# A change to a kernel

A Trainium2 kernel in raw Bass. Each change is traced through the code before it is run; then its result is given, and at the end why.

## The inputs

From the reference program:

~~~python
D_MODEL = 1024
BATCH = 1
SEQ = 1024
DEPTH = 2
DEC_BATCH = 8
DEC_SEQ = 1
PAST_LEN = 4096
PAGE_SIZE = 128
N_EVEN = (DEPTH + 1) // 2
N_ODD = DEPTH // 2
A_HEADS = 4
A_DK = 128
A_DV = 128
A_QK = A_HEADS * A_DK
A_WIDTH = A_HEADS * A_DV
A_CONV_CH = 2 * A_QK + A_WIDTH
CONV_W = 4
DELTA_CHUNK = 64
B_HEADS = 8
B_KV = 2
B_HPG = B_HEADS // B_KV
B_DH = 64
B_WIDTH = B_HEADS * B_DH
N_BRANCH = 3
B_KV_COLS = N_BRANCH * 2 * B_KV * B_DH
CMP_BLK = 32
SEL_BLK = 64
SEL_TOPK = 16
WINDOW = 512
SEL_QBLK = 64
WIN_QBLK = 128
B_SCALE = B_DH ** -0.5
EVEN_SIZES = (A_CONV_CH, A_HEADS, A_HEADS, A_WIDTH, B_WIDTH, B_KV_COLS, B_HEADS * N_BRANCH)
EVEN_IN = A_CONV_CH + 2 * A_HEADS + A_WIDTH + B_WIDTH + B_KV_COLS + B_HEADS * N_BRANCH
C_HEADS = 4
C_DK = 128
C_DV = 256
C_QK = C_HEADS * C_DK
C_WIDTH = C_HEADS * C_DV
C_LOWRANK = 16
GLA_TAU = 16.0
GLA_CHUNK = 16
ODD_SIZES = (C_QK, C_QK, C_WIDTH, C_LOWRANK, C_WIDTH)
ODD_IN = 2 * C_QK + 2 * C_WIDTH + C_LOWRANK
NEG = -1e30
~~~

The reference program's inputs, by name, type and shape:

~~~text
x_prompt: float32 [1, 1024, 1024]
x_sample: float32 [8, 1, 1024]
cache_nsa_kv: float32 [320, 1, 128, 4, 2, 64]
state_nsa_win: float32 [1, 8, 512, 2, 2, 64]
state_delta_conv: float32 [1, 8, 3, 1536]
state_delta_S: float32 [1, 8, 4, 128, 128]
state_gla_S: float32 [1, 8, 4, 128, 256]
page_table: int32 [8, 32]
w_in_even: float32 [1, 1024, 3360]
conv_w_delta: float32 [1, 4, 1536]
delta_A_log: float32 [1, 4]
delta_dt_bias: float32 [1, 4]
delta_norm_g: float32 [1, 128]
w_out_even: float32 [1, 1024, 1024]
w_in_odd: float32 [1, 1024, 3088]
w_gla_gate2: float32 [1, 16, 512]
b_gla_gate2: float32 [1, 512]
gla_norm_g: float32 [1, 256]
w_out_odd: float32 [1, 1024, 1024]
w_ffn_gate: float32 [2, 1024, 2816]
w_ffn_up: float32 [2, 1024, 2816]
w_ffn_down: float32 [2, 2816, 1024]
ln_g: float32 [2, 2, 1024]
ln_b: float32 [2, 2, 1024]
~~~

## The kernel

This version passes the check below. Parts that the changes do not touch are left out, as marked.

~~~python
import math
from contextlib import ExitStack, contextmanager
import numpy as np
import concourse.bass as bass
from concourse import mybir
from concourse.alu_op_type import AluOpType as ALU
ACT = mybir.ActivationFunctionType
F32 = mybir.dt.float32
I32 = mybir.dt.int32
F32R = mybir.dt.float32r
AX = mybir.AxisListType
P = 128
D = 1024
KD = D // P
T = 1024
TT = T // P
NS = 8
N = T + NS
# ... lines 19 to 25 left out
GV = 256
PAGES = 32
PGRP = 4
NG = PAGES // PGRP
Q_A, K_A, V_A, GATE_A, Q_B, K_CMP, V_CMP, K_SEL, V_SEL, K_WIN, V_WIN, SMALL = 0, 4, 8, 12, 16, 20, 21, 22, 23, 24, 25, 26
# ... lines 31 to 78 left out
def twin(nc, name, shape, part=None):
    offset = -(-nc.sbuf_base // 32) * 32
    rounded = list(shape)
    if part:
        offset += part[0] * N * 4
        rounded[1] = part[1] - part[0]
    with nc.sbuf_tensor(name, shape, F32) as tile:
        yield tile, nc.alloc_sbuf_tensor_at(name + "_rounded", rounded, F32R, offset=offset)
class Ring:
    def __init__(self, nc, stack, name, kn, load):
        self.nc, self.name, self.load = nc, name, load
        self.raw, self.lo = stack.enter_context(twin(nc, name + "_w", [P, 2, kn, P]))
        self.hi = stack.enter_context(nc.sbuf_tensor(name + "_w_hi", [P, 2, kn, P], F32R))
# ... lines 92 to 178 left out
def split_weights(pool, r, w_in, w_split, raw, hi, lo, steps, per, first=0):
# ... lines 180 to 188 left out
def project_even_phase(nc, r, name, chunks, load, out, small, ring):
    total = chunks[-1][1]
    flat = out[:].rearrange("p k n -> p (k n)")
    with phase(nc) as ctx:
        raw, hi, lo = ring.raw, ring.hi, ring.lo
# ... lines 194 to 303 left out
        self.ln, self.rows, self.low = ln, rows, low
# ... lines 305 to 309 left out
def chain_phase(nc, r, layer, tag, lay, load_out, reload, odd=None):
    KH = KF // 2
# ... lines 312 to 317 left out
    def at(name, shape, dt, block):
# ... lines 319 to 321 left out
    with phase(nc) as ctx:
        raw, lo = ctx.enter_context(twin(nc, tag + "_w", [P, 3 * KH, P]))
        hi = ctx.enter_context(nc.sbuf_tensor(tag + "_w_hi", [P, 3 * KH, P], F32R))
# ... lines 325 to 689 left out
        def _(act):
# ... lines 691 to 764 left out
            else:
                act.preload_act_table_set("natural_log_exp_and_others")
                for n, (_, rows) in enumerate(tiles):
# ... lines 768 to 773 left out
                    act.activation(row_stat[0:rows, n, 2:3], row_stat[0:rows, n, 1:2], ACT.Ln, bias=r.bias[0:rows, 0:1],
                                   scale=1 / D).then_inc(row_logged, 1)
                    act.wait_ge(row_logged, n + 1)
                    act.activation(row_stat[0:rows, n, 2:3], row_stat[0:rows, n, 2:3], ACT.Exp,
                                   scale=-0.5).then_inc(row_rstd, 1)
        @block.vector
        def _(v):
# ... lines 781 to 788 left out
            def fold(nm, c):
                sums = sums_a if nm is na else sums_b
                sq = nm.rows[:, :, cols(c)]
# ... lines 792 to 802 left out
            def scale(nm, c):
# ... lines 804 to 987 left out
def rows_gates_phase(nc, r):
    S = r.H[:, SMALL, :]
# ... lines 990 to 992 left out
    with phase(nc) as ctx:
        def sb(name, shape):
            return ctx.enter_context(nc.sbuf_tensor("rg_" + name, shape, F32))
        rows_, tail = sb("rows", [P, TT, 512]), sb("conv_tail", [11, 12 * P])
# ... lines 997 to 1018 left out
        def _(sp):
            def keys(s):
# ... lines 1021 to 1060 left out
        def _(pe):
# ... lines 1062 to 1078 left out
            def score(s):
                pe.wait_ge(q_spread, 1)
                pe.wait_ge(kt_kept, s + 1)
                mm = pe.matmul(r.ps[0:R, 6, :], Qs[:, s, :], KT[:, s % 2, :], start=(s == 0), stop=(s == NS - 1))
                mm.then_inc(win_scored, 1)
# ... lines 1084 to 1102 left out
        def _(act):
            def rows(n):
                _, count, cols, dst, _ = units[n]
                act.wait_ge(rows_turned, 2 * n + 1)
                act.copy(dst[0:count, :], r.ps[0:count, n % 2 * 2, :]).then_inc(rows_kept, 1)
            act.preload_act_table_set("natural_log_exp_and_others")
            act.wait_ge(tables_set, 1)
            act.activation(z[B, :], S[B, :], ACT.Exp, scale=-1.0).then_inc(beta_exped, 1)
            act.activation(z[C, :], S[C, :], ACT.Exp, scale=-1.0).then_inc(nsa_exped, 1)
# ... lines 1112 to 1116 left out
            act.activation(az[G, :], az[G, :], ACT.Exp, scale=-1.0).then_inc(abs_exped, 1)
            act.wait_ge(abs_exped, 1)
            act.activation(az[G, :], az[G, :], ACT.Ln, bias=1.0).then_inc(abs_logged, 1)
            for s in range(NS):
                act.wait_ge(k_turned, s + 1)
                if s >= 2:
                    act.wait_ge(win_scored, s - 1)
                act.copy(KT[:, s % 2, :], r.ps[:, 4 + s % 2, :]).then_inc(kt_kept, 1)
# ... lines 1125 to 1128 left out
            act.copy(r.tok[0:NS, 8, :], r.ps[0:NS, 2, 3 * NSMALL:4 * NSMALL]).then_inc(tok_kept, 1)
        @block.vector
        def _(v):
# ... lines 1132 to 1147 left out
            v.tensor_scalar(z[G, :], S[G, :], par[G, 0:1], None, ALU.add).then_inc(z_ready, 1)
# ... lines 1149 to 1160 left out
            v.reciprocal(S[Z, :], z[Z, :]).then_inc(gates_ready, 1)
# ... lines 1162 to 1172 left out
            v.tensor_copy(S[G, T:N], z[G, T:N]).then_inc(g_summed, 1)
            for n in range(7, 11):
                rows(n)
            v.wait_ge(win_scored, NS)
# ... lines 1177 to 1179 left out
def even_core_phase(nc, r):
    flat = r.H[:].rearrange("p k n -> p (k n)")
    ORDER = tuple(range(TT))
    UNITS = [(t, g) for t in ORDER for g in range(2)]
    NU = len(UNITS)
# ... lines 1185 to 1196 left out
    for t, g in UNITS[:NU]:
        first.append(first[-1] + len(sel_groups(t)) + len(win_groups(t)))
    GT = first[-1]
    with phase(nc) as ctx:
        def sb(name, shape, dt=F32):
            return ctx.enter_context(nc.sbuf_tensor("ec_" + name, shape, dt))
        at = [0]
        def room(*shape):
            n = math.prod(shape)
            at[0] += n
            assert at[0] <= KD * N
            out = r.X[:].rearrange("p k n -> p (k n)")[:, at[0] - n:at[0]]
            return out if len(shape) == 1 else out.rearrange("p (a n) -> p a n", a=shape[0])
        Psel, Pwin = (r.H[:, K_CMP:K_CMP + 2, :].rearrange("p k n -> p (k n)")[:, s:e] for s, e in
                      ((0, 1024), (1024, 1664)))
# ... lines 1212 to 1218 stand in the diff
        PTw = [room(6, P), r.H[:, V_WIN, 0:6 * P].rearrange("p (b n) -> p b n", b=6)]
        ntop, den, coef = sb("ntop", [P, 2, 3]), sb("den", [P, 2, 3]), sb("coef", [P, 2, 3])
        KP = [room(PGRP, 384) for _ in range(2)]
        KT = room(2, 512)
        tables = room((SMALL_LEVELS + 1) * 32 + (LEVELS - SMALL_LEVELS) * P)
        n32, nfull = SMALL_LEVELS * 32, (LEVELS - SMALL_LEVELS) * P
        level32 = tables[:, 0:n32].rearrange("p (l n) -> p l n", n=32)
# ... lines 1226 to 1243 stand in the diff
         o_kept, cmp_weighed) = [nc.alloc_semaphore("ec_" + s) for s in
                    ("tables_in", "means_ready", "vcb_turned", "vcb_kept", "q_ready", "sel_scored", "win_scored",
                     "sel_masked", "win_masked", "sel_top", "win_top", "sel_exped", "win_exped", "sel_coef",
                     "win_coef", "sel_scaled", "win_scaled", "turned", "kept", "o_ready", "o_kept",
# ... lines 1248 to 1260 left out
            nc.alloc_semaphore("es_" + s) for s in
            ("q_zero", "q_spread", "k_turned", "kt_kept", "pooled", "mean_kept", "sc_ready", "sc_kept", "sc_stored")]
# ... lines 1263 to 1268 stand in the diff
        s_sel = r.ps[:, 0:2, :].rearrange("p b n -> p (b n)")
        s_win = r.ps[:, 2:4, :].rearrange("p b n -> p (b n)")
        O = s_win[:, 672:672 + P]
# ... lines 1272 to 1279 left out
            return r.ps[:, b, :].rearrange("p (h n) -> p h n", h=4)
        def p_bank(lv):
# ... lines 1282 to 1287 stand in the diff
        @block.sync
        def _(sp):
# ... lines 1290 to 1294 left out
            def load_pages(n):
# ... lines 1296 to 1298 left out
                for j in range(PGRP):
                    at_ = s * PAGES + c * PGRP + j
                    page = sp.value_load(r.pages[0:1, at_:at_ + 1], min_val=0, max_val=n_pool - 1)
                    sp.dma_start(KP[s % 2][:, j, :],
                                 cache[bass.ds(page, 1), :, 0:384].squeeze(0)).then_inc(kp_in[s % 2], 16)
                    sp.dma_start(r.v_packed[s, :, c * PGRP + j, :],
                                 cache[bass.ds(page, 1), :, 384:512].squeeze(0)).then_inc(v_packed[s % 2], 16)
# ... lines 1306 to 1331 left out
            sp.dma_start(r.o_dS_p[0, 0].rearrange("h d e -> d h e"), S[:]).then_inc(stored, 16)
# ... lines 1333 to 1339 left out
        def _(pool):
# ... lines 1341 to 1352 left out
            with pool.Fori(0, TT) as c:
# ... lines 1354 to 1356 left out
                pool.tensor_copy(VT[:], r.H[:, V_A:V_A + 4, cols]).then_inc(v_copied, 1)
# ... lines 1358 to 1360 left out
                pool.tensor_tensor(KTd[:], r.H[:, K_A:K_A + 4, cols], RN[:, 4:8, :], ALU.mult).then_inc(qk_ready, 1)
                pool.wait_ge(decay_ready, c + 1)
                pool.tensor_tensor(DL[:], DL[:], upper4, ALU.mult).then_inc(dl_masked, 1)
                pool.wait_ge(dl_masked, c + 1)
                pool.tensor_tensor(DLB[:], DL[:], BB[:], ALU.mult).then_inc(dlb_ready, 1)
                pool.wait_ge(qk_ready, c + 1)
                pool.tensor_tensor(QG[:], QT[:], EG[:], ALU.mult).then_inc(qg_ready, 1)
# ... lines 1368 to 1370 left out
                pool.tensor_tensor(DT32, ident32, AM32[:, 0], ALU.subtract).then_inc(dt_updated, 1)
# ... lines 1372 to 1381 left out
                pool.wait_ge(tables_in, 128)
                gate = r.H[:, GATE_A:GATE_A + 4, cols]
# ... lines 1384 to 1411 stand in the diff
                    return
                pe.wait_ge(sel_scaled, i * NU + (j + 1))
                pe.wait_ge(kept, i * GT + (first[j] + n + 1))
                for q, b in enumerate(sel_groups(t)[n]):
                    mm = pe.transpose(r.ps[:, 4, q * P:(q + 1) * P], Psel[:, b * P:(b + 1) * P], r.ident[:])
                mm.then_inc(turned, 1)
            def turn_win(i, j, n):
# ... lines 1419 to 1421 left out
                lo = max(0, t - 4)
                pe.wait_ge(win_scaled, i * NU + (j + 1))
                pe.wait_ge(kept, i * GT + (first[j] + len(sel_groups(t)) + n + 1))
                for q, b in enumerate(win_groups(t)[n]):
                    src = Pcmp[:] if b is None else Pwin[:, (b - lo) * P:(b - lo + 1) * P]
# ... lines 1427 to 1473 left out
            def each32(b, lhs, rhs):
                pe.sem_inc(ordered, 1)
                for h in H4:
                    for g in range(4):
                        at_ = slice(32 * g, 32 * g + 32)
                        mm = pe.matmul(bank32(b)[at_, h, :], lhs[at_, h, :], rhs[at_, h, :], start=True, stop=True)
                return mm
            def delta(c, k):
                if k == 0:
# ... lines 1483 to 1485 left out
                    pe.matmul(r.ps[:, 7, :], r.ones[:], SQ[:, 4:8, :], start=True, stop=True).then_inc(sums_ready, 1)
# ... lines 1487 to 1503 left out
                elif k == 3:
# ... lines 1505 to 1507 left out
                    each(7, KTd, QT).then_inc(kk_ready, 1)
# ... lines 1509 to 1539 left out
                elif k == 18:
# ... lines 1541 to 1547 left out
                    for h in H4:
                        pe.matmul(bank(6)[:, h, :], S[:, h, :], QG[:, h, :], start=(h == 0), stop=False,
                                  skip_group_check=True)
                elif k == 19:
                    pe.wait_ge(vn_ready, c + 1)
                    for h in H4:
                        mm = pe.matmul(bank(6)[:, h, :], VN[:, h, :], QK[:, h, :], start=False, stop=True,
                                       skip_group_check=True)
                    mm.then_inc(od_ready, 1)
                    each(7, KE, VN).then_inc(ds_ready, 1)
                elif k == 20:
                    pe.wait_ge(o_squared, c + 1)
                    pe.wait_ge(s_ready, c + 2)
                    pe.matmul(r.ps[:, 7, :], r.ones[:], OS, start=True, stop=True).then_inc(o_summed, 1)
            pe.wait_ge(means_ready, 2)
            pe.transpose(r.ps[0:32, 6, 0:P], vcbT[:], r.ident[:]).then_inc(vcb_turned, 1)
            pe.wait_ge(vcb_kept, 1)
            pe.wait_ge(q_spread, 1)
            pe.wait_ge(tables_in, 128)
            pe.sem_inc(turned, 1)
# ... lines 1568 to 1574 stand in the diff
                    for u in range(HALF):
                        j = half * HALF + u
                        if u % 2 == 0:
# ... lines 1578 to 1599 left out
        def _(act):
            act.preload_act_table_set("natural_log_exp_and_others")
            def exp_sel(i, j):
# ... lines 1603 to 1606 left out
                act.wait_ge(sel_top, i * NU + (j + 1))
                act.activation(Psel[:, 0:hi], s_sel[:, 0:hi], ACT.Exp, bias=ntop[:, s, 1:2],
                               accum_out=den[:, s, 1:2]).then_inc(sel_exped, 1)
            def exp_win(i, j):
# ... lines 1611 to 1613 left out
                act.wait_ge(win_top, i * NU + (j + 1))
# ... lines 1615 to 1618 left out
            def keep(i, j, n):
# ... lines 1620 to 1622 left out
                dst, at_ = (PTs[g], 4 * n) if n < n_sel else (PTw[g], 4 * (n - n_sel))
# ... lines 1624 to 1634 left out
            def pages_kept(c, s):
                act.wait_ge(k_turned, c * NS + (s + 1))
                act.copy(KT[:, s % 2, :], r.ps[:, 5, :]).then_inc(kt_kept, 1)
            def begin(c):
                act.wait_ge(ws_ready, c + 1)
                act.wait_ge(tables_in, 128)
                act.activation(SQ[:], r.H[:, Q_A:Q_A + 8, bass.ds(c * P, P)], ACT.Square).then_inc(squared, 1)
# ... lines 1642 to 1651 left out
            def delta(c, k):
                if k == 0:
                    act.wait_ge(sums_ready, c + 1)
                    act.activation(RN[:, 0:4, :], bank(6), ACT.Ln, bias=eps128[:, 0:1])
                    act.activation(RN[:, 4:8, :], bank(7), ACT.Ln, bias=r.bias[:, 1:2]).then_inc(logged, 1)
                    act.wait_ge(logged, c + 1)
                    act.activation(RN[:], RN[:], ACT.Exp, scale=-0.5).then_inc(rn_ready, 1)
                elif k == 1:
                    act.wait_ge(decay_in, c + 1)
                    act.activation(DL[:], DL[:], ACT.Exp)
                    act.activation(EG[:], GB[:], ACT.Exp)
                    act.activation(e4[:], tk[:, 4:12], ACT.Exp).then_inc(decay_ready, 1)
                elif 5 <= k <= 16 and k % 2:
                    lv = (k - 3) // 2
                    act.wait_ge(p_ready, c * LEVELS + (lv + 1))
                    if lv < SMALL_LEVELS:
                        act.copy(PS32, bank32(p_bank(lv))).then_inc(p_kept, 1)
                    else:
                        act.copy(PS[:], bank(p_bank(lv))).then_inc(p_kept, 1)
                elif k == 17:
                    act.wait_ge(uw_ready, c + 2)
                    act.activation(WT, bank(6), ACT.Copy, scale=-1.0).then_inc(wt_kept, 1)
                elif k == 19:
                    act.wait_ge(od_ready, c + 1)
                    act.activation(OS, bank(6), ACT.Square).then_inc(o_squared, 1)
                elif k == 20:
                    act.wait_ge(o_summed, c + 1)
# ... lines 1679 to 1684 stand in the diff
            act.wait_ge(tables_in, 128)
            exp_sel(0, 0)
            with act.Fori(0, TT // 2) as i:
                for half in range(2):
                    c = i * 2 + half
                    for u in range(HALF):
                        j = half * HALF + u
                        if u == 0:
                            begin(c)
                        if u % 2 == 0:
# ... lines 1695 to 1700 stand in the diff
                        if u == 1:
                            values_scaled(c)
                        if u % 2:
# ... lines 1704 to 1710 left out
                            delta(c, step(3 * u + 2))
                        pages_kept(c, u)
                        if u == 0:
# ... lines 1714 to 1719 stand in the diff
            v.memset(Pcmp[:], 0.0)
            v.tensor_reduce(kcb[:], r.H[:, K_CMP, 0:T].rearrange("p (c j) -> p c j", j=32), AX.X, ALU.add)
# ... lines 1722 to 1730 stand in the diff
                    mm = v.tensor_copy(Q32[64 * g:64 * g + 64, :, h + 4 * g], r.H[64 * g:64 * g + 64, Q_B + h, T:N])
            mm.then_inc(q_spread, 1)
            v.wait_ge(vcb_turned, 1)
# ... lines 1734 to 1739 left out
            v.sem_inc(win_scored, 1)
            v.sem_inc(sc_stored, 16)
            for u in range(2):
# ... lines 1743 to 1760 stand in the diff
                v.wait_ge(sel_scored, i * NU + (j + 1))
                v.tensor_tensor(s_sel[:, hi - P:hi], s_sel[:, hi - P:hi], causal[:], ALU.add).then_inc(sel_masked, 1)
                v.wait_ge(sel_masked, i * NU + (j + 1))
                v.tensor_reduce(ntop[:, s, 1:2], s_sel[:, 0:hi], AX.X, ALU.max, negate=True).then_inc(sel_top, 1)
            def max_win(i, j):
                t, g = UNITS[j]
                lo, hi = spans(t)
                s, w = j % 2, hi - lo
                v.wait_ge(win_scored, i * NU + (j + 2))
                v.tensor_tensor(s_win[:, w - P:w], s_win[:, w - P:w], causal[:], ALU.add)
                if t >= 4:
                    v.tensor_tensor(s_win[:, 0:P], s_win[:, 0:P], oldest[:], ALU.add)
                v.tensor_tensor(s_win[:, 640:672], s_win[:, 640:672], cmp_add[:, t, :], ALU.add).then_inc(win_masked, 1)
                v.wait_ge(win_masked, i * NU + (j + 1))
                v.tensor_reduce(ntop[:, s, 0:1], s_win[:, 640:672], AX.X, ALU.max, negate=True)
                v.tensor_reduce(ntop[:, s, 2:3], s_win[:, 0:w], AX.X, ALU.max, negate=True).then_inc(win_top, 1)
            def weigh_sel(i, j):
                t, g = UNITS[j]
                s, hi, pos = j % 2, spans(t)[1], j // 2
                v.wait_ge(sel_exped, i * NU + (j + 2))
                v.reciprocal(coef[:, s, 1:2], den[:, s, 1:2]).then_inc(sel_coef, 1)
                v.wait_ge(sel_coef, i * NU + (j + 1))
                v.tensor_scalar(Psel[:, 0:hi], Psel[:, 0:hi], coef[:, s, 1:2], gates[:, pos % 2, g, 1:2], ALU.mult,
                                ALU.mult).then_inc(sel_scaled, 1)
            def weigh_win(i, j):
                t, g = UNITS[j]
                s, w, pos = j % 2, spans(t)[1] - spans(t)[0], j // 2
                v.wait_ge(win_exped, i * NU + (j + 2))
                v.reciprocal(coef[:, s, 0:3:2], den[:, s, 0:3:2]).then_inc(win_coef, 1)
                v.wait_ge(win_coef, i * NU + (j + 1))
# ... lines 1791 to 1799 left out
            def evict(i, j):
                t, g = UNITS[j]
                v.wait_ge(o_ready, i * TT + (j // 2 + 2))
                v.tensor_scalar(flat[:, bass.ds(i * N + (Q_B * N + t * P), P)], O, 1.0, None, ALU.mult).then_inc(o_kept, 1)
# ... lines 1804 to 1811 left out
            def begin(c):
                v.tensor_copy(tk[:, 0:4], r.tok[:, bass.ds(c, 1), R_BETA:R_BETA + 4].squeeze(1))
                v.tensor_copy(tk[:, 4:8], r.tok[:, bass.ds(c, 1), R_G:R_G + 4].squeeze(1)).then_inc(tk_ready, 1)
            def delta(c, k):
                if k == 1:
# ... lines 1817 to 1819 left out
                    v.tensor_copy(BB[:], bank(7)).then_inc(gb_kept, 1)
# ... lines 1821 to 1823 left out
                    v.tensor_tensor(tk[:, 8:12], GB[:, :, P - 1], tk[:, 4:8], ALU.subtract).then_inc(decay_in, 1)
# ... lines 1825 to 1832 left out
                elif k == 3:
                    v.wait_ge(dlb_ready, c + 1)
                    v.wait_ge(kk_ready, c + 1)
                    for g in range(4):
                        at_ = slice(32 * g, 32 * g + 32)
                        mm = v.tensor_tensor(A32[at_], own(bank(6), g), own(DLB, g), ALU.mult)
                    mm.then_inc(a32_ready, 1)
                    v.tensor_tensor(AT[:], bank(6), DLB[:], ALU.mult).then_inc(at_ready, 1)
                    v.tensor_tensor(QK[:], bank(7), DL[:], ALU.mult).then_inc(qk_kept, 1)
                elif k == 4:
                    v.wait_ge(qg_ready, c + 1)
                    v.wait_ge(p_ready, c * LEVELS + 1)
                    v.tensor_tensor(D32, ident32, bank32(6), ALU.subtract).then_inc(d_updated, 1)
                elif 6 <= k <= 16 and k % 2 == 0:
# ... lines 1847 to 1849 left out
                    if lv < LEVELS - 1:
# ... lines 1851 to 1853 left out
                        elif lv == SMALL_LEVELS - 1:
                            for g in range(4):
                                at_ = slice(32 * g, 32 * g + 32)
# ... lines 1857 to 1861 left out
                    if lv < SMALL_LEVELS - 1:
                        mm = v.tensor_tensor(DT32, DT32, bank32(p_bank(lv)), ALU.subtract)
                    elif lv == SMALL_LEVELS - 1:
                        for g in range(4):
                            at_ = slice(32 * g, 32 * g + 32)
                            mm = v.tensor_tensor(own(DT, g), DT32[at_], bank32(p_bank(lv))[at_], ALU.subtract)
                    else:
                        mm = v.tensor_tensor(DT[:], DT[:], bank(p_bank(lv)), ALU.subtract)
                    mm.then_inc(dt_updated, 1)
                elif k == 18:
                    v.wait_ge(ws_ready, c + 2)
                    v.tensor_copy(VN, bank(7)).then_inc(vn_ready, 1)
                elif k == 19:
                    v.wait_ge(ds_ready, c + 1)
                    for h in H4:
                        mm = v.scalar_tensor_tensor(out=S[:, h, :], in0=S[:, h, :], scalar=EG[:, h, P - 1:P],
                                                    in1=bank(7)[:, h, :], op0=ALU.mult, op1=ALU.add)
                    mm.then_inc(s_ready, 1)
                elif k == 20:
                    v.wait_ge(ro_ready, c + 1)
                    v.scalar_tensor_tensor(out=RO[:], in0=bank(6), scalar=ng[:, 0:1], in1=RO[:], op0=ALU.mult,
# ... lines 1883 to 1889 stand in the diff
            with v.Fori(0, TT // 2) as i:
                for half in range(2):
                    c = i * 2 + half
                    for u in range(HALF):
# ... lines 1894 to 1903 left out
                        if u > 1:
                            delta(c, step(3 * u + 1 - u % 2))
# ... lines 1906 to 1911 stand in the diff
                            delta(c, step(3 * u + 1))
                        elif u < 6:
# ... lines 1914 to 1920 stand in the diff
                            delta(c, step(3 * u + 2))
                    if half == 0:
                        scores_kept(c, HALF - 1)
                evict(i, NU - 1)
                scores_kept(i * 2 + 1, HALF - 1)
def gla_phase(nc, r, first):
# ... lines 1927 to 1931 left out
    SQ = spare[:, 1536:2048].rearrange("p (h n) -> p h n", h=4)
    SR = [x[:, u * 1024:(u + 1) * 1024].rearrange("p (h e) -> p h e", h=4) for u in range(4)]
    az = [x[:, 2048 + 1024 * u:2048 + 1024 * u + 2 * CW].rearrange("p (m n) -> p m n", m=2) for u in range(2)]
    VB = [x[:, 4096 + 1024 * u:5120 + 1024 * u].rearrange("p (h e) -> p h e", h=4) for u in range(2)]
# ... lines 1936 to 1939 left out
    with phase(nc) as ctx:
        def sb(name, shape):
            return ctx.enter_context(nc.sbuf_tensor("gl_" + name, shape, F32))
# ... lines 1943 to 1945 left out
        ATT, RO, OS, S = sb("att", [P, 4, P]), sb("ro", [P, 4, P]), sb("os", [P, 8, P]), sb("s", [P, 4, GV])
# ... lines 1947 to 1985 left out
        def shifted(level, n):
            at = (level - 1) * P
# ... lines 1988 to 1995 left out
        def _(sp):
# ... lines 1997 to 2002 left out
            def load_row(s):
                sp.dma_start(VB[s % 2], r.v_rows[s:s + 1, :].to_broadcast([P, 4 * GV])).then_inc(vb_in[s % 2], 16)
# ... lines 2005 to 2026 left out
            sp.dma_start(r.o_gS_p[0, 0].rearrange("h d e -> d h e"), S[:]).then_inc(stored, 16)
# ... lines 2028 to 2030 left out
        def _(pool):
# ... lines 2032 to 2039 left out
            def keys(n):
# ... lines 2041 to 2060 left out
            def add_squares(c):
# ... lines 2062 to 2064 left out
                sq = OS[:].rearrange("p (h e) n -> p h e n", e=2)
                pool.tensor_tensor(SQ, sq[:, :, 0, :], sq[:, :, 1, :], ALU.add).then_inc(sq_summed, 1)
            def gate(c):
                pool.wait_ge(o_scaled, c + 1)
                out = r.H[:, OR_:OR_ + 8, cols(c)]
                pool.tensor_tensor(out, OS[:], out, ALU.mult).then_inc(gated, 1)
# ... lines 2071 to 2087 left out
        def _(act):
            act.preload_act_table_set("natural_log_exp_and_others")
            act.wait_ge(gate_in, 32)
            def log_gates(c):
# ... lines 2092 to 2098 left out
                for u in range(2):
                    act.activation(az[u], az[u], ACT.Exp, scale=-1.0).then_inc(exped, 1)
# ... lines 2101 to 2103 left out
            def decays(n):
# ... lines 2105 to 2112 left out
                act.activation(EB, r.LA[:, :, cols(n)], ACT.Exp, scale=1 / 16).then_inc(eb_ready, 1)
                act.activation(EN2[:, n % 2], r.LA[:, :, cols(n)], ACT.Exp, scale=-1 / 16).then_inc(decayed, 1)
                act.wait_ge(eb_ready, n + 1)
                act.copy(ends[:, n % 2], EB.rearrange("p h (b i) -> p h b i", i=16)[:, :, :, 15]).then_inc(ends_ready, 1)
            def values(n, u):
# ... lines 2118 to 2121 left out
                act.copy(VK[:, 4 * u:4 * u + 4], bank(u)).then_inc(vk_kept, 1)
            def keys(n):
# ... lines 2124 to 2126 left out
                act.copy(KT, bank(0)).then_inc(kt_kept, 1)
            def squares(c):
# ... lines 2129 to 2131 left out
                act.activation(OS[:], pair(4), ACT.Square).then_inc(o_squared, 1)
            def norms(c):
# ... lines 2134 to 2136 left out
                act.activation(RO[:], bank(1), ACT.Ln, bias=r.bias[:, 1:2], scale=1 / GV).then_inc(o_logged, 1)
                act.wait_ge(o_logged, c + 1)
                act.activation(RO[:], RO[:], ACT.Exp, scale=-0.5).then_inc(ro_ready, 1)
            def outers(s):
                act.wait_ge(vb_in[s % 2], 16 * (s // 2 + 1))
                for h in H4:
                    mm = act.activation(VB[s % 2][:, h, :], VB[s % 2][:, h, :], ACT.Copy,
                                        scale=r.H[:, OK + h, T + s:T + s + 1])
# ... lines 2145 to 2416 left out
def sample_even_phase(nc, r, first):
# ... lines 2418 to 2423 left out
    S = x[:, 0:NS * 512].rearrange("p (s h e) -> p s h e", s=NS, h=4)
# ... lines 2425 to 2436 left out
    with phase(nc) as ctx:
        def sb(name, shape):
            return ctx.enter_context(nc.sbuf_tensor("se_" + name, shape, F32))
# ... lines 2440 to 2446 left out
        sq, rn, bb = [sb(n, [P, 8, NS]) for n in ("sq", "rn", "bb")]
# ... lines 2448 to 2607 left out
        def _(act):
            act.preload_act_table_set("natural_log_exp_and_others")
            act.activation(sq[:], r.H[:, Q_A:Q_A + 8, T:N], ACT.Square).then_inc(squared, 1)
            act.wait_ge(sums_ready, 1)
            act.activation(rn[:], cols(0, 0, 8), ACT.Ln, bias=r.bias[:, 1:2]).then_inc(logged, 1)
# ... lines 2613 to 2615 left out
            act.activation(rn[:], rn[:], ACT.Exp, scale=-0.5).then_inc(rn_ready, 1)
            act.wait_ge(kc_turned, 1)
            for u in range(2):
                act.copy(KC[u].rearrange("p s n -> p (s n)"), r.ps[:, 6 + u, :]).then_inc(kc_kept, 1)
            act.wait_ge(ks_done, 1)
            act.copy(KS[:], r.ps[:, 1, 0:P]).then_inc(ks_kept, 1)
            act.wait_ge(vn_turned, 1)
            act.copy(vrow, r.ps[0:NS, 1, :]).then_inc(vrow_kept, 1)
# ... lines 2624 to 2626 left out
            def outers(s):
# ... lines 2628 to 2630 left out
                for h in range(HEADS):
                    mm = act.activation(tmp[:, s % 2, h, :], r.ps[:, 3 + s % 2, h * P:(h + 1) * P], ACT.Copy,
                                        scale=kn[:, h, s:s + 1])
# ... lines 2634 to 2639 left out
            act.activation(SC, SC, ACT.Exp, bias=ntop[:, 1:2], scale=0.125, accum_out=den[:, 1:2]).then_inc(sc_exped, 1)
            act.activation(SW, SW, ACT.Exp, bias=ntop[:, 2:3], scale=0.125, accum_out=den[:, 2:3]).then_inc(sw_exped, 1)
            act.wait_ge(o_summed, 1)
            act.activation(ro[:], cols(2, 256, 4), ACT.Ln, bias=r.bias[:, 1:2], scale=1 / P).then_inc(o_logged, 1)
            act.wait_ge(o_logged, 1)
            act.activation(ro[:], ro[:], ACT.Exp, scale=-0.5).then_inc(ro_ready, 1)
# ... lines 2646 to 2651 left out
        def _(v):
            v.tensor_copy(qkv[:], r.H[:, Q_A:Q_A + 12, T:N]).then_inc(qkv_copied, 1)
# ... lines 2654 to 2668 left out
            v.tensor_tensor(kn[:], qkv[:, 4:8, :], rn[:, 4:8, :], ALU.mult).then_inc(normed, 1)
            v.tensor_tensor(kw[:], dec[:], bb[:, 0:4, :], ALU.mult).then_inc(weighed, 1)
            v.wait_ge(normed, 1)
            v.tensor_tensor(prod[:], qn[:], kn[:], ALU.mult).then_inc(prod_ready, 1)
            v.tensor_tensor(vn[:], qkv[:, 8:12, :], bb[:, 0:4, :], ALU.mult).then_inc(vn_ready, 1)
# ... lines 2674 to 2681 left out
            v.tensor_tensor(vn[:], vn[:], turned[:, :, 0:NS], ALU.subtract).then_inc(delta_ready, 1)
# ... lines 2683 to 2760 left out
def build(nc, a, outs):
# ... lines 2762 to 2777 left out
    r.v_packed = nc.dram_tensor("v_packed", [NS, P, PAGES, P], F32, kind="Internal").ap()
    r.sc_means = nc.dram_tensor("sc_means", [NS, PAGES, 4, 2 * P], F32, kind="Internal").ap()
    r.w_ffn_gate, r.w_ffn_up, r.w_ffn_down = a["w_ffn_gate"], a["w_ffn_up"], a["w_ffn_down"]
# ... lines 2781 to 2786 stand in the diff
        r.ones, r.ones_d = sb("ones", [P, P]), sb("ones_d", [P, P])
        r.bias = sb("bias", [P, 2])
# ... lines 2789 to 2792 left out
        def low(tag):
            return nc.sbuf_tensor("Xl_" + tag, [P, KD, N], F32R)
        def view(w):
            return w.rearrange("(k p) n -> p k n", p=P)
        def whole(w):
            half = w.shape[1] // 2
            return lambda m, u, shift: [
                ((slice(None), slice(s, s + half), slice(None)), w[:, s:s + half, bass.ds(m * P + shift, P)])
                for s in (0, half)]
        w_even = view(a["w_in_even"][0])
        def load_even(m, u, shift):
            if shift is None:
                c0 = 2056 + 64 * (m - 16)
                return [((slice(None), slice(None), slice(64 * g, 64 * g + 64)),
# ... lines 2807 to 2809 left out
        every = slice(None)
        even_small = [((every, every, slice(R_BETA, R_BETA + 4)), w_even[:, :, 1536:1540]),
                      ((every, every, slice(R_G, R_G + 4)), w_even[:, :, 1540:1544]),
                      ((every, every, slice(R_NSA, R_NSA + 24)), w_even[:, :, 3336:3360])]
        def load_out_even(m):
            cols = slice(m * P, (m + 1) * P)
            w_out = view(a["w_out_even"][0])
            tail = a["w_out_even"][0, 512:1024].rearrange("(g i p) n -> g p i n", g=2, p=64)
            return [((every, slice(0, 4), every), w_out[:, 0:4, cols]),
# ... lines 2819 to 2824 stand in the diff
            r.tail = even.enter_context(nc.sbuf_tensor("tail", [P, 12, 11], F32))
            r.pages = even.enter_context(nc.sbuf_tensor("pages", [1, NS * PAGES], I32))
# ... lines 2827 to 2830 left out
            r.tok = even.enter_context(nc.sbuf_tensor("tok", [P, 9, NSMALL], F32))
            r.srows = even.enter_context(nc.sbuf_tensor("srows", [NS, 768], F32))
            r.SW = even.enter_context(nc.sbuf_tensor("sw", [64, 516], F32))
            with nc.sbuf_tensor("VR", [P, TT, 2 * P], F32) as r.VR:
                rows_gates_phase(nc, r)
                even_core_phase(nc, r)
            view_at = lambda name, dt, block: nc.alloc_sbuf_tensor_at(name, [P, KD, P], dt, offset=base + block * N * 4)
            first = view_at("c0_first", F32, SMALL), view_at("c0_first_hi", F32R, K_WIN), view_at("c0_first_lo", F32R, SMALL)
# ... lines 2839 to 2852 left out
        r.H = H1
# ... lines 2854 to 2890 left out
~~~

## The check

Each version is built for the chip and then run in the instruction-level simulator with its race detector on. The run must end, and the outputs must be finite and agree with the reference within bounds. A version can fail by a data race, a semaphore race, a deadlock, NaN or inf, wrong values, a read of memory that it has not written, or a refusal by the build. The simulator fills memory that was never written with NaN and refuses most reads of bytes that still belong to an earlier tile.

## Change 1, to the kernel above

~~~diff
--- before.py
+++ after.py
@@ -1212,7 +1212,6 @@
         causal, oldest = sb("causal", [P, P]), sb("oldest", [P, P])
         cmp_add, cmp_one = sb("cmp_add", [P, TT, 32]), sb("cmp_one", [P, 32])
         kcb, vcbT, vcb = sb("kcb", [P, 32]), sb("vcbT", [P, 32]), sb("vcb", [32, P])
-        QS = sb("q", [P, 2, P])
         gates = sb("gates", [P, 2, 2, 3])
         Pcmp = sb("pcmp", [P, P])
         PTs = [room(8, P), r.H[:, V_SEL, 0:8 * P].rearrange("p (b n) -> p b n", b=8)]
@@ -1226,18 +1225,30 @@
         level = tables[:, n32:n32 + nfull].rearrange("p (l n) -> p l n", n=P)
         ident32 = tables[:, n32 + nfull:n32 + nfull + 32].unsqueeze(1).to_broadcast([P, 4, 32])
         A32, D32, DT32, PS32 = [room(4, 32) for _ in range(4)]
+        key_tile = lambda name, at_: nc.alloc_sbuf_tensor_at("ec_" + name, [P, T], F32R, offset=r.h_base + at_ * N * 4)
+        q_tiles = lambda name, offset: nc.alloc_sbuf_tensor_at("ec_" + name, [P, 2, P], F32R, offset=offset)
+        KSEL = [key_tile("ksel0", SMALL), key_tile("ksel1", K_SEL)]
+        KWIN = [sb("kwin0", [P, T], F32R), key_tile("kwin1", K_WIN)]
+        am = room(8 * P)
+        sel_high = nc.alloc_sbuf_tensor_at("ec_sel_high", [P, T], F32R, offset=r.x_base + (at[0] - 8 * P) * 4)
+        QQ = [q_tiles("q0", r.x_base + at[0] * 4), q_tiles("q1", r.h_base + (V_WIN * N + 6 * P) * 4)]
+        room(2 * P)
+        KCMP = [nc.alloc_sbuf_tensor_at(f"ec_kcmp{g}", [P, 32], F32R, offset=r.x_base + (at[0] + 32 * g) * 4)
+                for g in range(2)]
+        room(64)
         upper, pool32, ng = sb("upper", [P, P]), sb("pool32", [P, 32]), sb("ng", [P, 1])
         ones128, eps128 = sb("ones128", [P, P]), sb("eps128", [P, 1])
         SCs, means = sb("sc_stage", [64, 512]), sb("means", [P, 2, 2 * P])
         Q32 = sb("q32", [P, NS, 32])
-        SQ, RN = sb("sq", [P, 8, P]), sb("rn", [P, 8, P])
-        QT, KTd, VT, GB, BB, DL, DLB, EG, QG, QK, KE, VB, S = [
-            sb(n, [P, 4, P]) for n in ("qt", "kt", "vt", "gb", "bb", "dl", "dlb", "eg", "qg", "qk", "kd", "vb", "s")]
-        am = room(8 * P)
+        SQ = sb("sq", [P, 8, P])
+        RN, win_high = ctx.enter_context(twin(nc, "ec_rn", [P, 8, P]))
+        win_high = win_high[:].rearrange("p h n -> p (h n)")
+        QT, KTd, VT, GB, BB, DL, DLB, EG, QG, QK, KE, S = [
+            sb(n, [P, 4, P]) for n in ("qt", "kt", "vt", "gb", "bb", "dl", "dlb", "eg", "qg", "qk", "kd", "s")]
         AM = am.rearrange("p (u h n) -> p u h n", u=2, h=4)
         AM32 = am[:, 0:2 * P].rearrange("p (u h n) -> p u h n", u=2, h=4)
         AT, Dm, DT, PS, KBG, RO = BB, QT, KTd, DLB, VT, GB
-        WT, VN, OS = SQ[:, 0:4, :], RN[:, 0:4, :], RN[:, 4:8, :]
+        WT, VB, VN, OS = SQ[:, 0:4, :], SQ[:, 4:8, :], RN[:, 0:4, :], RN[:, 4:8, :]
         tk, e4, bg = sb("tk", [P, 12]), sb("e4", [P, 8]), sb("bg", [P, 4])
         (tables_in, means_ready, vcb_turned, vcb_kept, q_ready, sel_scored, win_scored, sel_masked, win_masked,
          sel_top, win_top, sel_exped, win_exped, sel_coef, win_coef, sel_scaled, win_scaled, turned, kept, o_ready,
@@ -1263,6 +1274,8 @@
         mean_stored = [nc.alloc_semaphore(f"es_mean_stored{u}") for u in range(2)]
         v_packed = [nc.alloc_semaphore(f"es_v_packed{u}") for u in range(2)]
         shifted = nc.alloc_semaphore("es_shifted")
+        k_rounded, k_lowered, k_ready, kc_rounded, kc_ready, q_rounded = [nc.alloc_semaphore("ec_" + s) for s in (
+            "k_rounded", "k_lowered", "k_ready", "kc_rounded", "kc_ready", "q_rounded")]
         cleared, ordered, a32_ready = [nc.alloc_semaphore("ed_" + s) for s in ("cleared", "ordered", "a32_ready")]
         kp_in = [nc.alloc_semaphore(f"es_kp_in{u}") for u in range(2)]
         block = ctx.enter_context(nc.Block())
@@ -1282,6 +1295,9 @@
             return 7 if lv % 2 else 6
         def d_bank(lv):
             return 6 if lv % 2 else 7
+        def raw_q(i, pos, rows):
+            t = ORDER[pos % TT]
+            return flat[rows, bass.ds(i * N + (pos // TT * N + Q_B * N + t * P), P)]
         def spans(t):
             lo = max(0, t - 4) * P
             return lo, (t + 1) * P
@@ -1384,28 +1400,27 @@
                 pool.tensor_tensor(gate, RO[:], gate, ALU.mult).then_inc(chunk_done, 1)
         @block.tensor
         def _(pe):
+            def score(dst, g, keys):
+                pe.matmul(dst, QQ[g][:, 0, :], keys, start=True, stop=False)
+                return pe.matmul(dst, QQ[g][:, 1, :], keys, start=False, stop=True)
             def scores_sel(i, j):
                 t, g = UNITS[j]
-                rows, pos = slice(64 * g, 64 * g + 64), j // 2
                 lo, hi = spans(t)
-                pe.wait_ge(q_ready, i * TT + (pos + 1))
+                pe.wait_ge(q_ready, i * NU + (j + 1))
                 pe.wait_ge(sel_exped, i * NU + (j + 1))
                 for s in range(0, hi, 512):
                     e = min(hi, s + 512)
-                    mm = pe.matmul(s_sel[:, s:e], QS[rows, pos % 2, :], r.H[rows, K_SEL, s:e], start=True, stop=True)
+                    mm = score(s_sel[:, s:e], g, KSEL[g][:, s:e])
                 mm.then_inc(sel_scored, 1)
             def scores_win(i, j):
                 t, g = UNITS[j]
-                rows, pos = slice(64 * g, 64 * g + 64), j // 2
                 lo, hi = spans(t)
                 pe.wait_ge(win_exped, i * NU + (j + 1))
                 pe.wait_ge(o_kept, i * TT + (j // 2 + 1))
                 for s in range(0, hi - lo, 512):
                     e = min(hi - lo, s + 512)
-                    pe.matmul(s_win[:, s:e], QS[rows, pos % 2, :], r.H[rows, K_WIN, lo + s:lo + e], start=True,
-                              stop=True)
-                pe.matmul(s_win[:, 640:672], QS[rows, pos % 2, :], kcb[rows, :], start=True,
-                          stop=True).then_inc(win_scored, 1)
+                    score(s_win[:, s:e], g, KWIN[g][:, lo + s:lo + e])
+                score(s_win[:, 640:672], g, KCMP[g][:]).then_inc(win_scored, 1)
             def turn_sel(i, j, n):
                 t, g = UNITS[j]
                 if n >= len(sel_groups(t)):
@@ -1568,7 +1583,10 @@
             pe.sem_inc(o_ready, 1)
             pe.sem_inc(uw_ready, 1)
             pe.sem_inc(ws_ready, 1)
+            pe.wait_ge(k_ready, 1)
             scores_sel(0, 0)
+            pe.wait_ge(k_ready, 2)
+            pe.wait_ge(kc_ready, 1)
             with pe.Fori(0, TT // 2) as i:
                 for half in range(2):
                     c = i * 2 + half
@@ -1679,6 +1697,21 @@
                     act.activation(RO[:], bank(7), ACT.Ln, bias=r.bias[:, 1:2], scale=1 / 128).then_inc(o_logged, 1)
                     act.wait_ge(o_logged, c + 1)
                     act.activation(RO[:], RO[:], ACT.Exp, scale=-0.5).then_inc(ro_ready, 1)
+            def round_q(i, j):
+                pos, g = j // 2 + 1, j % 2
+                own_, other = slice(64 * g, 64 * g + 64), slice(64 - 64 * g, 128 - 64 * g)
+                for rows in (other, own_):
+                    mm = act.activation(QQ[g][rows, 0, :], raw_q(i, pos, own_), ACT.Copy, scale=0.125)
+                mm.then_inc(q_rounded, 1)
+            for g in range(2):
+                round_q(0, g - 2)
+            for n, (high, tile0, tile1, raw) in enumerate(((sel_high[:], KSEL[0], KSEL[1], K_SEL),
+                                                           (win_high, KWIN[0], KWIN[1], K_WIN))):
+                act.copy(tile0[0:64, :], r.H[0:64, raw, 0:T]).then_inc(k_rounded, 1)
+                act.copy(high[64:128, :], r.H[64:128, raw, 0:T]).then_inc(k_rounded, 1)
+            for n, (tile1, raw) in enumerate(((KSEL[1], K_SEL), (KWIN[1], K_WIN))):
+                act.wait_ge(k_lowered, n + 1)
+                act.copy(tile1[64:128, :], r.H[64:128, raw, 0:T]).then_inc(k_ready, 1)
             act.sem_inc(sel_exped, 1)
             act.sem_inc(win_exped, 1)
             act.sem_inc(kept, 1)
@@ -1695,6 +1728,7 @@
                             delta(c, step(3 * u))
                         keep_sel(i, j, 0)
                         exp_win(i, j)
+                        round_q(i, j)
                         if u > 1:
                             delta(c, step(3 * u + 1 - u % 2))
                         keep_sel(i, j, 1)
@@ -1714,6 +1748,13 @@
                             delta(c, 1)
         @block.vector
         def _(v):
+            def lower_q(i, j):
+                pos, g = j // 2 + 1, j % 2
+                own_ = slice(64 * g, 64 * g + 64)
+                v.wait_ge(q_rounded, i * NU + (j + 3))
+                v.scalar_tensor_tensor(out=QQ[g][own_, 1, :], in0=raw_q(i, pos, own_), scalar=0.125,
+                                       in1=QQ[g][own_, 0, :].bitcast(F32), op0=ALU.mult,
+                                       op1=ALU.subtract).then_inc(q_ready, 1)
             v.memset(ones128[:], 128.0)
             v.memset(eps128[:], 128e-6)
             v.memset(S[:], 0.0).then_inc(s_ready, 1)
@@ -1722,9 +1763,30 @@
             v.tensor_reduce(vcbT[:], r.H[:, V_CMP, 0:T].rearrange("p (c j) -> p c j", j=32), AX.X,
                             ALU.add).then_inc(means_ready, 1)
             v.memset(Q32[:], 0.0).then_inc(q_zero, 1)
+            for g in range(2):
+                v.memset(QQ[g][64 - 64 * g:128 - 64 * g, 1, :].bitcast(F32), 0.0)
+            for g in range(2):
+                lower_q(0, g - 2)
+            for n, (high, tile0, tile1, raw) in enumerate(((sel_high[:], KSEL[0], KSEL[1], K_SEL),
+                                                           (win_high, KWIN[0], KWIN[1], K_WIN))):
+                v.wait_ge(k_rounded, 2 * n + 1)
+                v.tensor_tensor(tile0[64:128, :], r.H[0:64, raw, 0:T], tile0[0:64, :].bitcast(F32), ALU.subtract)
+                v.wait_ge(k_rounded, 2 * n + 2)
+                v.tensor_tensor(tile1[0:64, :], r.H[64:128, raw, 0:T], high[64:128, :].bitcast(F32),
+                                ALU.subtract).then_inc(k_lowered, 1)
             v.wait_ge(means_ready, 1)
             v.tensor_scalar(kcb[:], kcb[:], 1 / 32, None, ALU.mult)
             v.tensor_scalar(vcbT[:], vcbT[:], 1 / 32, None, ALU.mult).then_inc(means_ready, 1)
+            v.wait_ge(means_ready, 2)
+            for g in range(2):
+                rows = slice(64 * g, 64 * g + 64)
+                v.tensor_copy(KCMP[g][rows, :], kcb[rows, :]).then_inc(kc_rounded, 1)
+            v.wait_ge(kc_rounded, 2)
+            for g in range(2):
+                rows = slice(64 * g, 64 * g + 64)
+                mm = v.tensor_tensor(KCMP[g][64 - 64 * g:128 - 64 * g, :], kcb[rows, :], KCMP[g][rows, :].bitcast(F32),
+                                     ALU.subtract)
+            mm.then_inc(kc_ready, 1)
             v.wait_ge(q_zero, 1)
             for h in range(4):
                 for g in range(2):
@@ -1743,18 +1805,11 @@
                 v.sem_inc(mean_stored[u], 64)
             def fetch(i, pos):
                 t = ORDER[pos % TT]
-                v.tensor_scalar(QS[:, pos % 2, :], flat[:, bass.ds(i * N + (pos // TT * N + Q_B * N + t * P), P)], 0.125,
-                                None, ALU.mult).then_inc(q_ready, 1)
                 if pos < TT:
                     v.tensor_copy(gates[:, pos % 2, :, :], gate_view[:, t, :, bass.ds(i, 1), :].squeeze(2))
                 else:
                     for g in range(2):
                         v.tensor_copy(gates[:, pos % 2, g, :], r.tok[:, t, bass.ds(i * 3 + (R_NSA + 12 * g + 3), 3)])
-            def fetch_after(i, j):
-                v.wait_ge(win_scored, i * NU + (j + 2))
-                if j > NU - 4:
-                    v.wait_ge(sel_scaled, i * NU + (j + 2))
-                fetch(i, (j - 1) // 2 + 2)
             def max_sel(i, j):
                 t, g = UNITS[j]
                 s, hi = j % 2, spans(t)[1]
@@ -1883,7 +1938,6 @@
                                            op1=ALU.mult).then_inc(o_scaled, 1)
             for pos in range(2):
                 t = ORDER[pos]
-                v.tensor_scalar(QS[:, pos, :], r.H[:, Q_B, t * P:(t + 1) * P], 0.125, None, ALU.mult).then_inc(q_ready, 1)
                 v.tensor_copy(gates[:, pos, :, :], gate_view[:, t, :, 0, :])
             max_sel(0, 0)
             weigh_sel(0, 0)
@@ -1906,6 +1960,7 @@
                         weigh_win(i, j)
                         if u == 1:
                             delta(c, 2)
+                        lower_q(i, j)
                         pages_kept(c, u)
                         max_sel(i, j + 1)
                         if u % 2:
@@ -1914,7 +1969,7 @@
                             delta(c, step(3 * u + 2))
                         weigh_sel(i, j + 1)
                         if j % 2:
-                            fetch_after(i, j)
+                            fetch(i, (j - 1) // 2 + 2)
                         if u == 0:
                             delta(c, 1)
                         elif u % 2 or u == 6:
@@ -2781,6 +2836,7 @@
     with ExitStack() as ctx:
         def sb(name, shape, dt=F32):
             return ctx.enter_context(nc.sbuf_tensor(name, shape, dt))
+        r.x_base = -(-nc.sbuf_base // 32) * 32
         r.X, r.Xh = ctx.enter_context(twin(nc, "X", [P, KD, N]))
         r.ps = ctx.enter_context(nc.psum_tensor("ps", [P, 8, 512], F32))
         r.ident = sb("ident", [P, P])
@@ -2819,6 +2875,7 @@
                     ((slice(0, 64), slice(4, 8), every), tail[0][:, :, cols]),
                     ((slice(64, 128), slice(4, 8), every), tail[1][:, :, cols])]
         base = -(-nc.sbuf_base // 32) * 32
+        r.h_base = base
         r.H = ctx.enter_context(nc.sbuf_tensor("H0", [P, 27, N], F32))
         with ExitStack() as even:
             r.bufT = even.enter_context(nc.sbuf_tensor("bufT", [P, 12, 24], F32))
~~~

### Trace

1. Hunks in order.
- Tiles: `QS` (1 KiB) and the separate `VB` (2 KiB) go. `KWIN[0]` (4 KiB) comes. `KSEL[0]` is laid over H block SMALL, `KSEL[1]` over K_SEL, `KWIN[1]` over K_WIN, `QQ[1]` over V_WIN columns 768 to 1023. `QQ[0]`, `KCMP` and `sel_high` lie in X; `win_high` lies over RN; `VB` becomes `SQ[:, 4:8, :]`.
- Six semaphores are added, and `raw_q`.
- PE: `score` makes two F32R matmuls; `q_ready` now counts units; waits on `k_ready` and `kc_ready` are added.
- ACT: `round_q` and the key rounding.
- Vector: `lower_q`, key residues and KCMP; `fetch_after` is removed.
- Build: `r.x_base` and `r.h_base`.

2. Space. The SBUF change is 4096 - 1024 - 2048 = +1024 bytes; the total cannot be formed. X rooms: 1024 + 768 + 3072 + 1024 = 5888. With `lv` reaching 6 at k=16, LEVELS looks like 7, and SMALL_LEVELS about 5, so tables are 6*32 + 2*128 = 448 and the four 32-wide tiles 512, giving 6848. Then 1024 + 256 + 64 gives 8192, under `assert at[0] <= KD * N` (8256). The two level constants are in omitted lines, so this sum is an inference.

3. Addresses. `r.x_base = -(-nc.sbuf_base // 32) * 32` is taken just before `twin`, which uses the same formula. `sel_high` starts at `at[0] - 8 * P`, which is `am`. `QQ[0]` starts at `at[0]` and `room(2 * P)` reserves it; `KCMP` takes 2*32 columns and `room(64)` reserves them. `QQ[1]` begins after the `6 * P` columns of `PTw[1]` and ends at 1024. Key tiles are T wide, so columns T:N of those blocks survive for the sample phase.

4. Arithmetic. For g=0, `KSEL[0]` rows 0:64 hold the rounded key and rows 64:128 the residue. QQ plane 0 holds q_hi in both halves; plane 1 holds q_lo in its own half and zero in the other. The sum is q_hi*k_hi + q_hi*k_lo + q_lo*k_hi. For g=1 the halves are mirrored: `tile1[64:128]` rounded, `tile1[0:64]` residue. KCMP follows the same pattern. Only q_lo*k_lo is dropped, so the values stay close to the product.

5. Does the in-place key rounding destroy its source early? ACT increments `k_rounded` after `tile0[0:64]` (1) and after `high[64:128]` (2). Vector reads H[0:64] at count 1, then at count 2 overwrites rows 0:64 of K_SEL through `tile1[0:64]`. The ACT reader of those rows finished by count 1, and the other reader is the preceding Vector instruction, on a strict FIFO queue. ACT rewrites rows 64:128 only after `act.wait_ge(k_lowered, n + 1)`. The window pass uses counts 3 and 4, then `k_lowered` 2. PE waits for `k_ready` 1 and 2, which follow both engines' writes. Closed.

6. Do the scratch copies collide with their hosts? ACT does not reach `begin(0)` or RN until after `k_lowered` 2, when Vector has read `win_high`. The AM writes follow `a32_ready`, issued by Vector in `delta(c, 3)`, after its `sel_high` read. An initial clear of `am` in omitted Pool lines cannot be judged.

7. Vector operand rules. `lower_q` reads both inputs at `own_`; residues read H[0:64] with tile0[0:64], and H[64:128] with high[64:128]; KCMP reads `kcb[rows]` with `KCMP[g][rows]`. Each pair starts in one quadrant, as the Trainium skill's VectorE page asks. KCMP reads `kcb` after `v.wait_ge(means_ready, 2)` and its own rounding after `kc_rounded` 2. The memset through `.bitcast(F32)` writes zeros, which are already rounded; whether a build check objects to that producer is not shown.

8. Counts. Start: `round_q(0, -2)` and `(0, -1)` give pos 0, g 0 and 1, `q_rounded` 2; the matching `lower_q` wait for 1 and 2 and bring `q_ready` to 2. Units 0 and 1 need 1 and 2. Trip j=0: `q_rounded` 3, `lower_q` waits 3, `q_ready` 3, used by unit 2. Middle i=1, j=5: wait 16+8=24, and 2+16+6=24 increments exist. Last i=3, j=15: wait 66, and 2+64=66. Units of the next i need i*16+17, supplied by `lower_q(i, 14)`, which gives exactly i*16+17.

9. Is QQ overwritten while PE reads it? `round_q(i, j)` writes `QQ[j % 2]`, used by unit j. It follows `exp_win(i, j)`, which waits `win_top`, which follows `win_scored` of unit j. The unit's selected scores were issued earlier, and the Trainium skill's TensorE page says matmuls complete in program order. `lower_q` then waits for `q_rounded`. No cycle appears: `round_q` itself waits for nothing.

10. The deleted wait on `sel_scaled`. For j above 12 the old fetch read pos 8, and at i=3 `flat` block Q_B+4 is K_CMP, where Psel lies. Is the new read there unordered? `raw_q(3, 8)` reads Psel columns 0:128 at j=14 and 15. ACT reads after `win_top` of unit j, issued by Vector later than `weigh_sel(i, j)`, so that write is done. The next write, `exp_sel(i, j + 1)`, is on ACT and waits for `sel_top`, issued after `lower_q(i, j)`. Vector's own read follows `q_rounded`, which carries the same order. The values are finite and unused, so the wait is replaced by a chain.

11. Eviction. `round_q` reads position j//2+1 before `evict` writes it, since that output depends on this q; pos 8 reads the next head. Gates: `fetch` at odd j fills the slot last read by `weigh_win(i, j)`, issued before it. Its readers come at unit j+3, behind a `sel_exped` wait whose `sel_top` was issued after the fetch.

12. VB in SQ. `begin(c)` squares into all of SQ after `ws_ready` c+1; for c=1 that is 2, after chunk 0's U/W products on PE. PE reads SQ 4:8 in `delta(c, 0)`, and ACT waits `sums_ready` there, before `values_scaled(c)` at u=1. The VB lines are omitted, but WT already lived in SQ over the same span. Between those points nothing printed rereads the squares.

13. PSUM. Each `score` pair opens and closes its group back to back, so no foreign `start=True` falls between. The compressed scores at 640:672 use new columns in bank 3 after the 512:640 group has closed; that clearing of bits occurred before as well, with one matmul. The partial O group in that bank depends on omitted lines and sees no additional kind of clear.

14. Weighing. No certain fault emerged. Left are an unseen clear of `am`, the unseen level constants, and a builder view of the bitcast memset. The riskiest new access is `raw_q` over Psel in the last trip, closed by `act.wait_ge(win_top, i * NU + (j + 1))` and by `sel_top` following `lower_q`. The forecast is a pass.

Verdict before the run: it passes the check (chance of passing: 80 in 100).

### Result

The version failed with a data race.

~~~text
RaceCondition: Single-core race (core 0)
WRITE(ec_ksel1_1489) without proper synchronization with prior op READ(H0) which is DVE instruction #244, but this WRITE is only synchronized with DVE instructions through #232.
Prior Instruction I-9508 : DVE TensorTensor wait:S[ec_k_rounded]>=1 out=[dt.float32r@ec_ksel0_1488_set+65536:[[1024, 64], [1, 1024]]] in=[dt.float32@H0_set+22704:[[27864, 64], [1, 1024]], dt.float32@ec_ksel0_1488_set:[[1024, 64], [1, 1024]]] op=AluOpType.subtract 
Current Instruction I-9510 : DVE TensorTensor wait:S[ec_k_rounded]>=2 out=[dt.float32r@ec_ksel1_1489_set:[[1024, 64], [1, 1024]]] in=[dt.float32@H0_set+1806000:[[27864, 64], [1, 1024]], dt.float32@ec_sel_high_1491_set+65536:[[1024, 64], [1, 1024]]] op=AluOpType.subtract  update:S[ec_k_lowered]++1
~~~

## Trying a fix

The prior READ(H0), DVE #244, is `tile0[64:128] = H[0:64] - tile0[0:64]`, reading rows 0:64 of K_SEL (offset 22704 = 22 * 1032). The current WRITE, I-9510, is the next subtraction, into `KSEL[1]` rows 0:64, which change 1 laid over those bytes. Its wait, `ec_k_rounded` >= 2, brings only ACT's progress, and ACT knew the DVE only through #232. Step 5 took the Vector queue's order for the missing edge. That read has no increment, so nothing can wait for its end. A repair can count the read's completion and make the Vector wait for it before the overwrite. `k_lowered` can carry it: two increments per pass, a wait for `2 * n + 1` between them, and ACT waiting for `2 * n + 2`. The same loop mends the same slip on K_WIN.

~~~diff
--- before.py
+++ after.py
@@ -1711,5 +1711,5 @@
                 act.copy(high[64:128, :], r.H[64:128, raw, 0:T]).then_inc(k_rounded, 1)
             for n, (tile1, raw) in enumerate(((KSEL[1], K_SEL), (KWIN[1], K_WIN))):
-                act.wait_ge(k_lowered, n + 1)
+                act.wait_ge(k_lowered, 2 * n + 2)
                 act.copy(tile1[64:128, :], r.H[64:128, raw, 0:T]).then_inc(k_ready, 1)
             act.sem_inc(sel_exped, 1)
@@ -1771,6 +1771,8 @@
                                                            (win_high, KWIN[0], KWIN[1], K_WIN))):
                 v.wait_ge(k_rounded, 2 * n + 1)
-                v.tensor_tensor(tile0[64:128, :], r.H[0:64, raw, 0:T], tile0[0:64, :].bitcast(F32), ALU.subtract)
+                v.tensor_tensor(tile0[64:128, :], r.H[0:64, raw, 0:T], tile0[0:64, :].bitcast(F32),
+                                ALU.subtract).then_inc(k_lowered, 1)
                 v.wait_ge(k_rounded, 2 * n + 2)
+                v.wait_ge(k_lowered, 2 * n + 1)
                 v.tensor_tensor(tile1[0:64, :], r.H[64:128, raw, 0:T], high[64:128, :].bitcast(F32),
                                 ALU.subtract).then_inc(k_lowered, 1)
~~~

The overwrite of rows 0:64 now follows the completed read in both passes. `k_lowered` ends at 4; the Vector waits for 1 and 3, ACT for 2 and 4, and every count is supplied without ACT owing anything in between, so no deadlock appears. No space is added. A later increment comes after the counted ones on the same engine. What remains is a hidden second fault: an unseen Pool clear of `am`, or the left-out `VB` lines. Chance of passing: 77 in 100.

The patched version passed the check.

The run confirms that the counted read and the Vector's own wait order both overwrites for the race detector; nothing was run on a chip. For the check the patch cures the fault and keeps the whole change. "nothing can wait for its end" is too wide: the second subtract's `k_lowered` covers the read, but only after the overwrite. "without ACT owing anything" is also false: ACT owes the `k_rounded` increments, which it gives without waiting.

## Why change 1 failed

The rule comes from the message: on one Vector queue, a write over bytes that an earlier instruction reads needs a wait or an explicit drain that shows the read completed. Before the change no printed tile of this phase lay over K_SEL or K_WIN (`c0_first_hi` takes K_WIN only after the phase), and PE read both blocks straight from `r.H`, so these lines had no such overwrite.

ACT's wait has to move with the new count. The old `n + 1` would release its write of rows 64:128 while the second subtract may still read them.

A chip is likely unharmed (not run), so the patch cures the fault for the check. By the Trainium skill's VectorE page, in its model of held instructions, the second subtract is held: its inputs start in quadrant 2 after a first input in quadrant 0, and its output moves from quadrant 2 to 0. A held instruction starts only when earlier Vector instructions have finished. The checker does not credit this.

On a chip. Only the checker objects to this; by the code and the pages no harm to the result on a chip follows (not run).

The trace in hindsight. Step 5 failed. It found the right pair, then closed it with "the other reader is the preceding Vector instruction, on a strict FIFO queue", which took issue order for completion order. The same new code shows the habit that was missing: at `kc_rounded` and at `v.wait_ge(means_ready, 2)` Vector waits on its own increments. That was a visible hint, although those guard reads after writes. Step 7 looked at start quadrants only within each instruction. Comparing them between the two would have given the chip argument that step 5 lacked.

The counts in step 8 recount correctly: 24 of 24, 66 of 66, and i*16+17 after `lower_q(i, 14)`. Step 10 misstates a number: at j = 15 the old fetch read pos 9, not pos 8; its argument about the new reads does not rest on that. Step 11's conclusion on the gates slot holds, but its reason, "issued before it", is again queue order; the edge comes from the `v.wait_ge(sel_coef, ...)` in `weigh_sel(i, j + 1)`, which stands between the read and `fetch`. Step 14's "No certain fault emerged" inherits step 5's error. The patched version passed, so the doubts that step 14 listed did not turn into a failure of the check.

To carry over. When a new tile is laid over a buffer and converted in place, check each overwrite against earlier reads on the same engine, and require, before the overwrite, an explicit drain of that engine or a wait on an increment that the reader or a later compute instruction of that engine carries, either directly or through another engine that has waited on such an increment. Between two Vector instructions, queue order alone does not satisfy the race detector.
